# A change to a kernel

A Trainium2 kernel in raw Bass. Each change is traced through the code before it is run; then its result is given, and at the end why.

## The inputs

From the reference program:

~~~python
D_MODEL = 1024
BATCH = 1
SEQ = 1024
DEPTH = 2
N_MIXERS = 3
POOL_WINDOWS = (2, 4, 8, 16)
POOL_GROUPS = len(POOL_WINDOWS)
POOL_GROUP_DIM = D_MODEL // POOL_GROUPS
SGU_CHUNK = 128
SGU_WIDTH = D_MODEL
SGU_HEAD_DIM = 128
SGU_HEADS = SGU_WIDTH // SGU_HEAD_DIM
MLA_HEADS = 16
MLA_Q_LORA = 256
MLA_KV_LORA = 128
MLA_NOPE = 128
MLA_ROPE = 64
MLA_V = 128
ROPE_THETA = 10000.0
Q_BLOCK = 128
D_FF = 4 * D_MODEL
RMS_EPS = 1e-6
LN_EPS = 1e-5
MAX_POS_OFFSET = 4096
N_POOL_LAYERS = len(range(0, DEPTH, N_MIXERS))
N_SGU_LAYERS = len(range(1, DEPTH, N_MIXERS))
N_MLA_LAYERS = len(range(2, DEPTH, N_MIXERS))
DEPTH_2 = 1
GRID_W = 64
HEAD_DIM = 64
D_MIX = D_MODEL
A_HEADS = 8
A_KV_HEADS = 2
B_HEADS = 8
A_WIDTH = A_HEADS * HEAD_DIM
A_KV_WIDTH = A_KV_HEADS * HEAD_DIM
B_WIDTH = B_HEADS * HEAD_DIM
SPLITS = (A_WIDTH, A_KV_WIDTH, A_KV_WIDTH, A_WIDTH, B_WIDTH, B_WIDTH, B_WIDTH, B_WIDTH)
D_IN = sum(SPLITS)
AXIS_DIM = HEAD_DIM // 2
ROPE_PAIRS = AXIS_DIM // 2
def setup_inputs(seed=0):
    out = dict(first_inputs(seed))
    for name, value in second_inputs(seed + 1).items():
        if name != "x":
            out[name + "_2"] = value
    return out
def setup_inputs(seed=0):
    import zlib
    import numpy as np
    out = dict(_drawn_inputs(seed))
    spreads = {}
    factors = {'sgu_ln_g': 4.222,
     'sgu_ln_b': 8.0,
     'sgu_b_s': 2.808,
     'norm_gain_2': 8.0,
     'q_norm_a_2': 8.0,
     'k_norm_a_2': 8.0,
     'na_rpb_2': 35.89,
     'final_norm_gain_2': 7.776}
    for name, (base, spread) in spreads.items():
        noise = np.random.default_rng([zlib.crc32(name.encode()), seed]).standard_normal(out[name].shape)
        drawn = base * np.exp(spread * noise) if base else spread * noise
        out[name] = __import__('jax').numpy.asarray(drawn.astype(out[name].dtype))
    for name, factor in factors.items():
        out[name] = (out[name] * factor).astype(out[name].dtype)
    return out
~~~

## The kernel

This version passes the check below. Parts that the changes do not touch are left out, as marked.

~~~python
import concourse.bass as bass
import numpy as np
from concourse import mybir
F32 = mybir.dt.float32
F32R = mybir.dt.float32r
ALU = mybir.AluOpType
ACT = mybir.ActivationFunctionType
AX_X = mybir.AxisListType.X
P = 128
S = 1024
D = 1024
KT = D // P
NH = 2
H = S // NH
F = 4 * D
UC = 256
UNIT = KT * UC
CHUNKS = F // UC
FT = UC // P
MODS = 6 * KT
# ... lines 21 to 50 left out
STEPS = ("start opening prepare ahead split weights_lo ada mods norm pool up down values normalise_v spatial gates mix "
         "resplit spill project scale_x rotation heads v_a silu plain vals attend_start attend attend_end "
         "finish").split()
class Tally:
    def __init__(self):
        self.n = dict.fromkeys("u w c uc un a d t h b q s st n sp ada mod x g o ol r v v2 vg".split(), 0)
# ... lines 57 to 88 left out
def build(nc, x_in, cols_in, const_in, ada_w, pool_w, sgu_in, sgu_ws, sgu_bs, sgu_out, w1, w2,
# ... lines 90 to 104 left out
    mod = sb("mod", [P, 2, MODS])
# ... lines 106 to 210 left out
    def tile(order, i):
        return (i // KT, i % KT) if order == "down" else (i % 4 // 2, 2 * (i // 4) + i % 2)
    def sums(order, hf):
        return SUM if order == "down" or hf == 0 else SUM2
    def adds(order, i):
        return sum(1 <= tile(order, n)[1] < KT - 1 for n in range(i + 1))
    def complete(order, hf):
        return KT * (hf + 1) if order == "down" else 14 + 2 * hf
    def pooled_tile(n):
        return KT - 2 - n // 2 * 2 + n % 2
    def mod_columns(cc):
        return Dn[:, 0, cc * KT:cc * KT + KT] if cc < 2 else A[:, 0, cc * KT:cc * KT + KT]
    def row_bank(cc, h):
        return PS_ALL[0:1, (2, 4, 0)[cc] + h, :]
# ... lines 225 to 233 left out
    d_ready, d_free = sem("d_ready"), sem("d_free")
# ... lines 235 to 249 left out
    ada_half, ada_sum, mod_done = sem("ada_half"), sem("ada_sum"), sem("mod_done")
# ... lines 251 to 275 left out
    def src_in(w, c):
        return w.rearrange("(k p) n -> p k n", p=P)[:, :, bass.ds(c * UC, UC)]
    def src_values(c, kh):
        return sgu_in.rearrange("(k p) n -> p k n", p=P)[:, 4 * kh:4 * kh + 4, D + c * H:D + (c + 1) * H]
    def src_w2(l, c):
        return w2[l].rearrange("(q p) n -> p q n", p=P)[:, bass.ds(c * FT, FT), :]
    def src_ada(l, cc, q):
        return ada_w[l].rearrange("(k p) n -> p k n", p=P)[:, 2 * q:2 * q + 2, bass.ds(cc * D, D)]
# ... lines 284 to 288 left out
        return [(w, before)] if before else []
    def banks(n):
        tiles = (n + P - 1) // P
        return [(0, 0, tiles // 2), (1, tiles // 2, tiles - tiles // 2)]
    def probs_t(x, u, kind, k, m):
        k += neighbourhood(u % QT)[0] // 2 if kind == "B" else 0
        return x[:, (u // 4) % 2, k:k + m, (u % 4) * P:(u % 4 + 1) * P]
    def key_tiles(kind, g):
        return range(KT) if kind == "A" else range(2 * (g % 2), 2 * (g % 2) + 6)
    def width(kind, u):
        return S if kind == "A" else neighbourhood(u % QT)[1] * GRID
    def nothing(T, *_):
        pass
    def walk(eng, parts):
        do = {**dict.fromkeys(STEPS, nothing), **parts}
        T = Tally()
        def ada(l, cc, q):
            do["ada"](T, l, cc, q)
            T.add(u=1, ada=1)
        def mods(l, cc):
            do["mods"](T, l, cc)
            T.add(mod=1)
        def split(src, kind=None):
            do["split"](T, src)
            if kind != "down":
                do["weights_lo"](T, T.n["u"], T.n["w"], 0, 2)
            T.add(u=1, w=1)
            T.n["uc"], T.n["un"] = T.n["un"], T.n["u"]
        def stores(kind, *args):
            n, dmas = {"heads": lambda what, j, nf: (2 * nf, 2 if what == "q" else 8), "plain": lambda *_: (4, 2),
                       "vals": lambda head, at, n: (QT, 4 if n == P else 2)}[kind](*args)
            for i in range(n):
                T.stored[(T.n["o"] + i) % SLOTS] += dmas
        def step(kind, nxt, counts, *args):
            if nxt is not None:
                split(nxt, kind)
            else:
                T.n["uc"] = T.n["un"]
            do[kind](T, *args)
            if "o" in counts:
                stores(kind, *args)
            T.add(c=1, **counts)
        def norm(which, order="down"):
            do["norm"](T, which, order)
            count_norm(which == 4)
            T.add(b=16, h=16, g=1)
        A4 = dict(a=4, t=4, h=4)
        D16 = dict(d=16)
        def count_norm(dual=False):
            T.add(q=2 * KT, s=0 if dual else 12, st=2 * KT if dual else 4, n=2)
        do["start"](T)
        do["opening"](T)
        T.add(q=KT)
        do["pool"](T)
        T.add(u=21, ada=8, mod=4, w=2, c=1, b=16, g=1, d=16)
        T.n["un"] = T.n["u"]
        def mlp(l, ada_passes):
            def up(par, nxt, first=False):
                step("up", nxt, A4, par, first)
            def down(par, nxt, ahead=4):
                step("down", nxt, D16, mod[:, l, 5 * KT:6 * KT], par, ahead)
            def passes(first, count, with_ada):
                def body(i):
                    for half_pass in range(2):
                        c = 2 * (i + first) + half_pass
                        if with_ada:
                            ada(1, i, 2 * half_pass)
                            ada(1, i, 2 * half_pass + 1)
                        up(1 - half_pass, src_w2(l, c))
                        down(half_pass, src_in(w1[l], c + 2))
                    if with_ada:
                        mods(1, i)
                per = dict(u=4, uc=4, un=4, w=4, c=4, a=8, d=32, t=8, h=8)
                if with_ada:
                    per.update(u=8, uc=8, un=8, ada=4, mod=1)
                T.loop(eng, count, per, body)
            split(src_in(w1[l], 1))
            if ada_passes:
                for q in range(4):
                    ada(0, 5, q)
# ... lines 369 to 378 stand in the diff
        mlp(0, 6)
        step("down", src_values(0, 0), D16, mod[:, 0, 5 * KT:6 * KT], 1, 0, 2)
        do["spill"](T)
        T.add(sp=1)
        norm(2)
        split(src_values(0, 1))
        do["values"](T, 0, range(1))
        T.add(a=1)
        split(src_values(1, 0))
        do["values"](T, 0, range(1, 8))
        T.add(a=7)
        split(src_values(1, 1))
        do["values"](T, 1, range(5))
        T.add(a=5)
        split(src_in(sgu_in, 0))
        do["values"](T, 1, range(5, 8))
        T.add(a=3, c=4)
        do["spatial"](T)
        def mix(j):
            do["mix"](T, j)
            T.add(d=4)
        do["normalise_v"](T)
        for j in range(4):
            do["prepare"](T, j)
            T.add(h=4)
            step("gates", src_in(sgu_in, j + 1) if j < 3 else src_in(sgu_out, 0), dict(a=4), j)
            mix(j)
        do["resplit"](T)
        T.add(h=2 * KT)
        for j in range(4):
            step("project", src_in(sgu_out, j + 1) if j < 3 else src_in(w1[1], 0), dict(d=4),
                 j, mod[:, 1, 2 * KT:3 * KT], j == 0, 3)
        norm(3, "project")
        do["rotation"](T)
        mlp(1, 0)
        step("down", src_in(w_in2, 0), D16, mod[:, 1, 5 * KT:6 * KT], 1, 0, 4)
        do["spill"](T)
        T.add(sp=1)
        norm(4)
        ahead = [src_in(w_in2, c) for c in range(1, 13)] + [src_in(w_out2, c) for c in range(4)] + [LOADED] * 2
        for T.lead in range(2):
            do["ahead"](T, ahead[T.lead])
        T.lead = 2
        def nxt(j):
            return ahead[j + T.lead]
        for j in range(2):
            step("heads", nxt(j), dict(a=4, o=4, ol=4, r=4), "q", j, FT)
        step("heads", nxt(2), dict(a=2, o=2, ol=2, r=2), "k", 0, 1)
        T.add(c=-1)
        do["v_a"](T)
        T.add(a=2)
        do["vals"](T, 0, P, P)
        stores("vals", 0, P, P)
        T.add(c=1, d=8, o=8, ol=8)
        for j in (3, 4):
            step("silu", nxt(j), dict(a=4), j - 3)
        for j in (5, 6):
            step("plain", nxt(j), dict(d=4, o=4, ol=4), "q", 8 + 4 * (j - 5))
        for j in (7, 8):
            step("plain", nxt(j), dict(d=4, o=4, ol=4), "k", 4 + 4 * (j - 7))
        for j in (9, 10):
            step("vals", nxt(j), dict(d=8, o=8, ol=8), 4 + 4 * (j - 9), 0, UC)
        for j in (11, 12):
            step("silu", nxt(j) if j < 12 else None, dict(a=4), 2 + j - 11)
        do["attend_start"](T)
        for kind in "AB":
            def pair(i, first=False, last=False, kind=kind):
                do["attend"](T, kind, i, ("A" if kind == "B" else None) if first else kind, last)
                T.add(v=PAIR, v2=2 * PAIR, vg=4)
            pair(0, first=True)
            T.loop(eng, 2, dict(v=PAIR, v2=2 * PAIR, vg=4), lambda i: pair(i + 1))
            pair(3, last=True)
        do["attend_end"](T)
        split(nxt(12))
        do["resplit"](T)
        T.add(h=2 * KT)
        for j in range(4):
            step("project", nxt(13 + j) if j < 3 else None, dict(d=4), j, ones[:, 0:KT], j == 0, 5)
        do["scale_x"](T)
        count_norm()
        T.add(x=2 * KT)
# ... lines 460 to 462 left out
    def load_head(eng, T, kind, i, e, what, ahead=0):
# ... lines 464 to 489 left out
    with block:
        @block.sync
        def _(sync):
# ... lines 493 to 505 left out
            def pool(T):
                for u in range(21):
                    if u == 8:
                        sync.dma_start(PW[:].rearrange("p (a n) -> p a n", a=KT), src_pool).then_inc(pool_w_loaded, 16)
                    src = src_in(w1[0], 0) if u == 20 else src_ada(0, u // 4, u % 4)
# ... lines 511 to 520 left out
            def spatial(T):
                sync.wait_ge(mod_done, T("mod"))
# ... lines 523 to 607 left out
            def rotation(T):
                sync.wait_ge(d_free, T("d"))
                sync.wait_ge(mod_done, T("mod"))
# ... lines 611 to 618 left out
            walk(sync, dict(start=start, ahead=load, ada=lambda T, l, cc, q: load(T, src_ada(l, cc, q)),
# ... lines 620 to 623 left out
        def _(pool):
# ... lines 625 to 636 left out
            def add_squares(T, order, i):
# ... lines 638 to 645 left out
                else:
                    reach(pool, stat_done, T("st", 2 * hf if order == "down" else 0))
                first = SQ[:, (i - 1) % 2, :] if k == 1 else acc_sum[:]
                nc.gpsimd.tensor_tensor(acc_sum[:], first, SQ[:, i % 2, :], ALU.add).then_inc(sum_done, 1)
            def constant_term():
# ... lines 651 to 656 left out
                pool.wait_ge(mod_done, 1)
                nc.gpsimd.tensor_tensor(shift[:].rearrange("p (g d) -> p g d", d=2),
                                        mod[:, 0, 0:KT].rearrange("p (g d) -> p g d", d=2),
# ... lines 660 to 673 left out
            def down(T, gate, par, ahead, then=None):
                if then not in (None, 4):
                    for i in range(2 * KT):
                        add_squares(T, "down", i)
# ... lines 678 to 754 left out
            walk(pool, dict(start=start, opening=opening, pool=pool_step, down=down,
# ... lines 756 to 758 left out
        def _(act):
# ... lines 760 to 793 left out
            def norm_hi(T, which, n):
                hf, k = n // KT, n % KT
                shift = 0.0 if which == 4 else mod[:, which // 2, (which % 2) * 3 * KT + k:(which % 2) * 3 * KT + k + 1]
                act.wait_ge(tb_ready, T("b", n + 1))
                nc.scalar.activation(Hhi[:, k, half(hf)], NB[:, n % 4, :], ACT.Identity, bias=shift).then_inc(hi_done, 1)
            def completed(T, order, i, at, then):
                act.wait_ge(d_free, at)
                square(T, order, i, then == 4, 6 if then == 1 else 0)
                if order == "down":
# ... lines 803 to 820 left out
            def copy_row(cc):
                act.wait_ge(row_ready, cc + 1)
                act.wait_ge(unit_done, 4 * cc + 4)
                for h in range(2):
                    nc.scalar.activation((rows[0:1, cc, half(h)] if cc < 2 else row2[0:1, 0, half(h)]),
                                         row_bank(cc, h), ACT.Copy).then_inc(row_copied, 1)
# ... lines 827 to 831 left out
            def pool(T):
# ... lines 833 to 842 left out
                act.wait_ge(mod_done, 2)
# ... lines 844 to 851 left out
            def norm(T, which, order):
# ... lines 853 to 857 left out
                for n in range(3 if order == "down" else 0, 2 * KT):
                    norm_hi(T, which, n)
            def down(T, gate, par, ahead, then=None):
                if then is not None:
                    for i in range(2 * KT):
                        completed(T, "down", i, T("d", i + 1), then)
# ... lines 864 to 870 left out
            def up(T, par, first):
                for hf in range(NH):
                    for f in range(FT):
                        i = hf * FT + f
                        act.wait_ge(a_ready, T("a", i + 1))
                        if first and i == 0:
                            act.wait_ge(lo_done, T("h"))
                        reach(act, ta_ready, T("t", i - 1))
                        nc.scalar.activation(TB[:, i % 2, :], up_bank(i, first), ACT.Relu).then_inc(a_free, 1)
                        act.wait_ge(a_free, T("a", i + 1))
                        act.wait_ge(lo_done, T("h", i - 1))
                        nc.scalar.activation(TA[:, i % 2, :], TB[:, i % 2, :], ACT.Square).then_inc(ta_ready, 1)
                        act.wait_ge(ta_ready, T("t", i + 1))
                        nc.scalar.activation(Mhi[:, par, f, half(hf)], TA[:, i % 2, :], ACT.Copy).then_inc(hi_done, 1)
# ... lines 885 to 966 left out
                    nc.scalar.activation(VF[:, hf, :], A[:, hf, :], ACT.Copy).then_inc(a_free, 1)
            def vals(T, head, at, n):
                for i in range(QT):
                    slot = slot_for(T, i)
                    act.wait_ge(d_ready, T("d", i + 1))
                    nc.scalar.activation(OH[:, slot, 0:n], Dn[:, i % 4, 0:n], ACT.Copy).then_inc(out_hi, 1)
            def silu(T, j):
                for i in range(4):
                    hf, f = i // 2, i % 2
                    act.wait_ge(a_ready, T("a", i + 1))
                    act.wait_ge(out_lo, T.n["r"])
                    nc.scalar.activation(X[:, j * FT + f, half(hf)], A[:, i % 2, :], ACT.Silu).then_inc(a_free, 1)
            def exp(T, u, kind, n):
                act.wait_ge(max_done, T("v", u + 1))
                reach(act, t_ready, T("v2", 2 * u - 2))
                scores = SB_[:, 2 * (u % 2):2 * (u % 2) + 2, :].rearrange("p b n -> p (b n)")[:, 0:n]
                if kind == "B":
                    scores = SC[:, u % 2, 0:n]
                nc.scalar.activation(PE_[:, u % 2, 0:n], scores, ACT.Exp, bias=neg_max[:, u % 4:u % 4 + 1],
                                     accum_out=den[:, u % 4:u % 4 + 1]).then_inc(exp_done, 1)
            def probs_hi(T, u, kind):
                for g, first, m in banks(width(kind, u)):
                    act.wait_ge(t_ready, T("v2", 2 * u + g + 1))
                    if u % 4 == 0:
                        reach(act, o_ready, T("vg", u // 4 - 1))
                    nc.scalar.activation(probs_t(PTh, u, kind, first, m), TP[:, g, 0:m * P]
                                         .rearrange("p (k q) -> p k q", q=P), ACT.Copy).then_inc(th_done, 1)
            def lower_half(T, g):
                act.wait_ge(o_ready, T("vg", g + 1))
                reach(act, os_done, T("vg", g - 1))
                nc.scalar.activation(OT[0:HD, g % 2, :], OB[HD:P, g % 2, :], ACT.Copy).then_inc(ot_done, 1)
            def attend(T, kind, i, before, last):
                for u in range(PAIR):
                    for w, k in lagged(u, 8, kind, before):
                        if w % 4 == 3:
                            lower_half(T, w // 4)
                    for w, k in lagged(u, 3, kind, before):
                        probs_hi(T, w, k)
                    for w, k in lagged(u, 1, kind, before):
                        exp(T, w, k, width(k, w))
            def attend_end(T):
                probs_hi(T, -3, "B")
                exp(T, -1, "B", width("B", -1))
                for u in (-2, -1):
                    probs_hi(T, u, "B")
                lower_half(T, -2)
                lower_half(T, -1)
            walk(act, dict(start=start, prepare=prepare, v_a=v_a, split=split, opening=opening,
                           norm=norm, pool=pool, up=up, down=down, values=values, gates=gates,
                           normalise_v=normalise_v, resplit=resplit, project=project, scale_x=scale_x, heads=heads,
                           vals=vals, silu=silu, plain=plain, attend=attend, attend_end=attend_end))
        @block.vector
        def _(dve):
            own = [0]
            def chained(instruction):
                own[0] += 1
                instruction.then_inc(dve_own, 1)
                dve.wait_ge(dve_own, own[0])
            def start(T):
                dve.wait_ge(c_ready, 1)
            def ada(T, l, cc, q, into=None):
                s = T.n["u"] % STAGES
                total = acc if into is None else into
                if q == 0 and into is None:
                    reach(dve, ada_sum, T("mod"))
                dve.wait_ge(stage_in[s], T.fill() * 16)
                reach(dve, unit_done, T("u"))
                if q == 0:
                    nc.vector.tensor_scalar(out=total[:], in0=stage[:, s, 0:D], scalar1=c_act[:, 0:1], scalar2=None,
                                            op0=ALU.mult).then_inc(ada_half, 1)
                else:
                    nc.vector.scalar_tensor_tensor(out=total[:], in0=stage[:, s, 0:D], scalar=c_act[:, 2 * q:2 * q + 1],
                                                   in1=total[:], op0=ALU.mult, op1=ALU.add).then_inc(ada_half, 1)
                dve.wait_ge(ada_half, T("ada", 1))
                nc.vector.scalar_tensor_tensor(out=total[:], in0=stage[:, s, D:2 * D],
                                               scalar=c_act[:, 2 * q + 1:2 * q + 2], in1=total[:], op0=ALU.mult,
                                               op1=ALU.add).then_inc(unit_done, 1)
            def mods(T, l, cc):
                dve.wait_ge(ada_sum, T("mod", 1))
                b = COLS[f"ada_b{l}"][0]
# ... lines 1047 to 1052 stand in the diff
                at = slice(first * UNIT // 2, after * UNIT // 2)
                ins = nc.vector.tensor_tensor(Wlo[:, w % 2, at], stage[:, u % STAGES, at],
                                              Whi[:, w % 2, at].bitcast(F32), ALU.subtract)
                if after == 2:
                    ins.then_inc(unit_done, 1)
            def make_gain(T, which):
                if which == 4:
                    nc.vector.tensor_scalar(out=g_sq[:, :, 0], in0=col("final_g"), scalar1=0.0, scalar2=1.0,
                                            op0=ALU.mult, op1=ALU.add).then_inc(g_sq_ready, 1)
                    nc.vector.tensor_tensor(g_sq[:, :, 1], col("final_g"), col("final_g"),
                                            ALU.mult).then_inc(g_sq_ready, 1)
                    nc.vector.tensor_tensor(gain[:, 4, :], col("final_g"), col("gain2"), ALU.mult).then_inc(gain_ready, 1)
                    return
                l, sc = which // 2, (which % 2) * 3 * KT + KT
                dve.wait_ge(mod_done, T("mod"))
                nc.vector.scalar_tensor_tensor(out=gain[:, which, :], in0=mod[:, l, sc:sc + KT], scalar=1.0,
                                               in1=col(("mix_g", "mlp_g")[which % 2] + str(l)), op0=ALU.add,
                                               op1=ALU.mult).then_inc(gain_ready, 1)
            def invert(T, hf, dual=False):
                if dual:
                    dve.wait_ge(stat_done, T("st", complete("down", hf)))
                    reach(dve, std_ready, T("n", hf))
                    dve.wait_ge(std1_ready, hf + 1)
                    nc.vector.tensor_scalar(out=both[:], in0=pair_of(hf, 0), scalar1=EPS, scalar2=None,
                                            op0=ALU.mult).then_inc(dve_own, 1)
                    own[0] += 1
                    dve.wait_ge(dve_own, own[0])
                    nc.vector.tensor_tensor(both[:], both[:], pair_of(hf, 1), ALU.add) \
                        .then_inc(both_ready, 1)
                dve.wait_ge(std_ready, T("n", hf + 1))
                reach(dve, rstd_ready, T("n", hf))
                nc.vector.reciprocal(rstd[:], std[:]).then_inc(rstd_own, 1)
            def opening(T):
                dve.wait_ge(const_loaded, 16)
                for hf in range(NH):
                    dve.wait_ge(x_std, hf + 1)
                    nc.vector.reciprocal(std1[:, hf, :], std1[:, hf, :]).then_inc(x_rstd, 1)
            def normed(n):
                k = pooled_tile(n)
                for hf, bank in enumerate((B7, B6)):
                    dve.wait_ge(x_spread, hf + 1)
                    if n >= 2:
                        reach(dve, po_ready, n - 1)
                    nc.vector.scalar_tensor_tensor(out=PH[:, n % 2, PAD + hf * H:PAD + (hf + 1) * H],
                                                   in0=X[:, k, half(hf)], scalar=0.5 if k < 2 else 1.0, in1=bank,
                                                   op0=ALU.mult, op1=ALU.mult).then_inc(tb_ready, 1)
            def pooled_pair(n):
                k, x = pooled_tile(n), PH[:, n % 2]
                dve.wait_ge(tb_ready, 2 * n + 2)
                nc.vector.tensor_tensor(PO[:, k, 1:S], x[:, PAD:PAD + S - 1], x[:, PAD + 1:PAD + S], ALU.subtract)
                nc.vector.tensor_tensor(PO[:, k, 0:1], x[:, PAD:PAD + 1], x[:, PAD:PAD + 1],
                                        ALU.subtract).then_inc(po_ready, 1)
            def pooled(n):
                k = pooled_tile(n)
                group, last, reach_back = k // 2, PH[:, n % 2, :], 1
                dve.wait_ge(set_ready, 6)
                dve.wait_ge(tb_ready, 2 * n + 2)
                for j in range(group + 1):
                    chained(nc.vector.tensor_tensor(PS[:, j % 2, PAD:], last[:, PAD:],
                                                    last[:, PAD - reach_back:PAD + S - reach_back], ALU.add))
                    last, reach_back = PS[:, j % 2, :], 2 * reach_back
                chained(nc.vector.scalar_tensor_tensor(out=PO[:, k, :], in0=last[:, PAD:],
                                                       scalar=1.0 / WINDOWS[group], in1=PH[:, n % 2, PAD:],
                                                       op0=ALU.mult, op1=ALU.subtract))
                chained(nc.vector.tensor_tensor(PF[:], last[:, PAD:PAD + 16],
                                                con("invc")[:, group * 16:(group + 1) * 16], ALU.mult))
                nc.vector.tensor_tensor(PO[:, k, 0:16], PF[:], PH[:, n % 2, PAD:PAD + 16],
                                        ALU.subtract).then_inc(po_ready, 1)
            def first_mods(count, *columns):
                dve.wait_ge(ada_sum, count)
                for cc in columns:
                    at = slice(cc * KT, (cc + 1) * KT)
                    ins = nc.vector.tensor_tensor(mod[:, 0, at], mod_columns(cc), col("ada_b0")[:, at], ALU.add)
                ins.then_inc(mod_done, 1)
            def pool(T):
                for n in range(6):
                    normed(n)
                    pooled(n)
                    if n == 4:
                        first_mods(1, 0, 1)
                        T.add(mod=1)
                        make_gain(T, 0)
                        T.add(mod=-1)
# ... lines 1136 to 1143 left out
                dve.wait_ge(mod_done, 2)
                chained(nc.vector.tensor_tensor(pg[:], mod[:, 0, 2 * KT:3 * KT], col("pool_scale"), ALU.mult))
# ... lines 1146 to 1156 left out
                T.add(mod=2)
                mods(T, 0, 3)
                add_pooled(3)
                T.add(mod=1)
                mods(T, 0, 4)
                T.add(u=-20, ada=-8, mod=-3)
# ... lines 1163 to 1182 left out
            def norm_lo(T, which, n):
                hf, k = n // KT, n % KT
                shift = 0.0 if which == 4 else mod[:, which // 2, (which % 2) * 3 * KT + k:(which % 2) * 3 * KT + k + 1]
# ... lines 1186 to 1198 left out
            def norm(T, which, order):
                begun = 3 if order == "down" else 0
# ... lines 1201 to 1210 left out
            def up(T, par, first):
                for hf in range(NH):
                    for f in range(FT):
                        split_lo(T, hf * FT + f, Mlo[:, par, f, half(hf)], Mhi[:, par, f, half(hf)])
# ... lines 1215 to 1228 left out
            def down(T, gate, par, ahead, then=None):
                add_to_x(T, gate, then, split_at=(4, 6))
# ... lines 1231 to 1449 left out
            walk(dve, dict(start=start, prepare=prepare, ada=ada, mods=mods, weights_lo=weights_lo,
                           opening=opening, norm=norm, pool=pool, up=up, down=down, values=values,
# ... lines 1452 to 1454 left out
        def _(pe):
# ... lines 1456 to 1465 left out
            def ada(T, l, cc, q):
                pass
            def mods(T, l, cc, total=None):
                pe.wait_ge(unit_done, T("u"))
                reach(pe, mod_done, T("mod"))
                sums_of = mod_columns(cc) if T.n["mod"] in (2, 3) else B6[:, 0:KT]
# ... lines 1472 to 1489 left out
            def both_stats(T, i):
                hf, k = tile("down", i)
# ... lines 1492 to 1504 left out
            def completed(T, i, then):
                if i == 2:
                    reach(pe, mod_done, T("mod"))
# ... lines 1508 to 1510 left out
                elif i == 9:
                    first_seven(T, "down", 0)
                elif i == 10:
                    eighth(T, "down", 0)
# ... lines 1515 to 1517 left out
            def ada_rows(u):
                cc, q = u // 4, u % 4
# ... lines 1520 to 1524 left out
                for k in range(2):
                    for h in range(2):
                        ins = nc.tensor.matmul(row_bank(cc, h), c_act[:, 2 * q + k:2 * q + k + 1],
# ... lines 1528 to 1532 left out
            def turn_rows(cc):
                pe.wait_ge(row_copied, 2 * cc + 2)
                row = rows[0:1, cc] if cc < 2 else row2[0:1, 0]
                for j in range(KT):
                    ins = nc.tensor.matmul(mod_columns(cc)[:, j:j + 1], row[:, j * P:(j + 1) * P], ones[0:1, 0:1],
# ... lines 1538 to 1570 left out
            def pool_group(T, j):
                g = 3 - j
                for i in range(4):
# ... lines 1574 to 1581 left out
                    if n == 13:
                        T.add(u=20, mod=3)
                        mods(T, 0, 4, acc2)
                        T.add(u=-20, mod=-3)
# ... lines 1586 to 1590 left out
            def pool(T):
# ... lines 1592 to 1594 left out
                pe.wait_ge(mod_done, 1)
# ... lines 1596 to 1598 left out
                T.add(u=16, mod=2)
                mods(T, 0, 3)
                T.add(u=-16, mod=-2)
                pool_group(T, 2)
                pool_group(T, 3)
            def up(T, par, first=False):
                pe.wait_ge(unit_done, T("uc"))
                for hf in range(NH):
                    if first:
                        for k in range(KT):
                            pe.wait_ge(lo_done, T("h", hf * KT + k + 1 - 2 * KT))
                            for f in range(FT):
                                tile_of_up(T, hf, f, k, True)
                        continue
                    for f in range(FT):
                        reach(pe, a_free, T("a", hf * FT + f - A_BANKS + 1))
                        for k in range(KT):
                            tile_of_up(T, hf, f, k, False)
# ... lines 1617 to 1621 left out
            def down(T, gate, par, ahead, then=None):
                pe.wait_ge(unit_done, T("uc"))
                for hf in range(NH):
                    for k in range(KT):
                        i = hf * KT + k
                        reach(pe, d_free, T("d", i - D_BANKS + 1))
                        for f in range(FT):
                            if i == 0:
                                pe.wait_ge(lo_done, T("h", -ahead))
                            ins = product(Dn[:, i % D_BANKS, :], weights(T, f * D + k * P),
                                          (Mhi[:, par, f, half(hf)], Mlo[:, par, f, half(hf)]), f == 0, f == FT - 1)
                        ins.then_inc(d_ready, 1)
                        if then is not None:
                            completed(T, i, then)
# ... lines 1636 to 1845 left out
            walk(pe, dict(start=start, v_a=v_a, ada=ada, mods=mods, opening=opening, norm=norm,
                          pool=pool, up=up, down=down, spatial=spatial, values=values, gates=up, mix=mix,
                          project=project, scale_x=scale_x, heads=heads, vals=vals,
                          silu=lambda T, j: up(T, 0), plain=plain, attend_start=attend_start,
# ... lines 1850 to 1882 left out
def kernel(**inputs):
# ... lines 1884 to 1887 left out
    arrays = {
# ... lines 1889 to 1900 left out
        "w1": g["mlp_w1"],
# ... lines 1902 to 1915 left out
~~~

## The check

Each version is built for the chip and then run in the instruction-level simulator with its race detector on. The run must end, and the outputs must be finite and agree with the reference within bounds. A version can fail by a data race, a semaphore race, a deadlock, NaN or inf, wrong values, a read of memory that it has not written, or a refusal by the build. The simulator fills memory that was never written with NaN and refuses most reads of bytes that still belong to an earlier tile.

## Change 1, to the kernel above

~~~diff
--- before.py
+++ after.py
@@ -369,10 +369,14 @@
             do["up"](T, 0, True)
             T.add(c=1, **A4)
             if ada_passes:
-                T.n["un"] = T.n["u"]
+                up(1, src_w2(l, 0))
                 mods(0, 5)
-                passes(0, ada_passes, True)
-            passes(ada_passes, CHUNKS // 2 - 1 - ada_passes, False)
+                down(0, src_in(w1[l], 2))
+                up(0, src_w2(l, 1))
+                down(1, src_in(w1[l], 3))
+                passes(1, ada_passes, True)
+            else:
+                passes(0, CHUNKS // 2 - 1, False)
             up(1, src_w2(l, CHUNKS - 2))
             down(0, src_w2(l, CHUNKS - 1))
         norm(1, "project")
@@ -1047,6 +1051,8 @@
                 sums_of = mod_columns(cc) if T.n["mod"] in (2, 3) else B6[:, 0:KT]
                 nc.vector.tensor_tensor(mod[:, l, bass.ds(cc * KT, KT)], sums_of,
                                         cols[:, bass.ds(cc * KT + b, KT)], ALU.add).then_inc(mod_done, 1)
+                if (l, cc) == (0, 5):
+                    dve.wait_ge(mod_done, T("mod", 1))
             def weights_lo(T, u, w, first, after):
                 if first == 0:
                     dve.wait_ge(w_hi, T("w", 1 + w - T.n["w"]))
~~~

### Trace

1. Hunks, in order.
 - `mlp`, ada branch: `T.n["un"] = T.n["u"]` goes. The first pass (c=0,1) is written out without `ada(1, ...)`, with `mods(0, 5)` between `up(1, ...)` and `down(0, ...)`; the loop becomes `passes(1, ada_passes, True)`. This touches units, weight slots, B6, `acc`, `unit_done`, `ada_sum` and `mod_done`.
 - Other branch: `passes(0, CHUNKS // 2 - 1, False)`.
 - Vector `mods`: a wait on `mod_done` for (0,5).

2. Chunk coverage. CHUNKS = 4096/256 = 16, so CHUNKS//2-1 = 7. Layer 0 formerly ran 6 passes with ada plus 1 without. It now runs one written-out pass plus 6 looped ones. Written out: w2 0, w1 2, w2 1, w1 3. Loop with first=1: i=0 gives c=2,3 and loads w1 4,5; i=3 gives c=8,9; i=5 gives c=12,13 and loads w1 14,15. The tail takes w2 14 and 15. `ada(1, i, ...)` still covers i=0..5. For layer 1, ada_passes is 0 and 7 passes run, as before. Every chunk occurs once.

3. Does losing `un = u` release PE too early? Let U be the unit count before `split(src_in(w1[l], 1))`. That split sets un=U+1; four adas bring u to U+5. `up(1, src_w2(l, 0))` splits: uc=un=U+1, then u=un=U+6. PE waits `unit_done` ≥ U+1. Vector increments it in program order: `weights_lo` for unit U gives U+1, and the adas follow. U+1 therefore already means that w1 chunk 1 has its low half. `T.n["un"], T.n["u"]` inside `split` closes this. The next `down(0)` gets uc=U+6, which covers w2 0.

4. Do the loop counts start correctly? The body adds 4 adas and 4 splits: u=8, w=4, c=4. At its end un=u and uc=u-1, so a steady loop needs un=u at entry. Entry now follows `down(1, src_in(w1[l], 3))`, whose split leaves un=u=U+9 and uc=U+8. That matches `uc=8, un=8`; the removed line is replaced by the splits themselves. Slots: w%2 sees four more weights at entry. The layer-1 loop advances u by 4 under `u % STAGES`, so a shift of 4 is equally aligned. `T.loop` is left out, and the verdict uses only the printed deltas.

5. `mods(0, 5)` on PE. It waits `unit_done` ≥ T("u") = U+6, where formerly U+5 sufficed. The sixth is w2 0's low half. Vector issues it in `split`, before the body of that `up`, so it never stands behind Vector's own wait on `ada_sum`. Vector then does the `split_lo` work, fed by ACT, fed by PE's matmuls; PE reaches `mods` afterwards and increments `ada_sum`. No cycle.

6. Is `acc` or B6 overwritten meanwhile? The next ada with q==0 is `ada(1, i, 0)` in the loop, after `mods`, and has `reach(dve, ada_sum, T("mod"))`. B6: mod is 4 here, so `sums_of` is `B6[:, 0:KT]`. `row_bank` gives bank starts 2, 4 and 0 for Dn, Dn and A; with four Dn banks, A is 0–1 and Dn 2–5, so ordinary up and down keep off bank 6. The first up's `up_bank` is left out, but the move only puts another up, with its `a_free` waits, ahead of the write. Loop mods have `reach(pe, mod_done, T("mod"))` before B6 is written again.

7. Is the gate read before it is written? `down(0, ...)` passes `mod[:, l, 5 * KT:6 * KT]` to `add_to_x` on Vector, now almost directly behind the write. The Trainium skill's Vector page says that the drain alone does not make a same-engine read-after-write safe, and that a semaphore does. The new `dve.wait_ge(mod_done, T("mod", 1))` supplies it. Value: the pool step ends with mod=4 after four increments (two `first_mods`-style waits at 1 and 2, then mods 3 and 4); (0,5) makes 5 and the wait asks for 5. Met by its own increment.

8. Does the new condition misfire in the loop? `(1, i) == (0, 5)` differs at its first member, so i is not decisive. For cc=3,4 it is false.

9. Do down's own waits survive? PE's `T("h", -4)` after `up(1)` asks for the first up's four low tiles, which belong to par 0, the one `down(0)` reads. `down(1)` after `up(0)` reads par 1, written by `up(1)`. The order alternates as in the loop.

10. Weighing: no fault is found. The riskiest access is the gate read in the first `down(0)`, closed by the added `mod_done` wait. Unseen `split` and `T.loop` bodies leave a small doubt. The forecast is that the version passes.

Verdict before the run: it passes the check (chance of passing: 88 in 100).

### Result

The version passed the check. It also gave the right result on a Trainium2 chip.

## Why change 1 passed

A near version failed with a data race:

~~~text
RaceCondition: Single-core race (core 0)
READ(mod_55) without proper synchronization with prior op WRITE(mod_55) which is DVE instruction #152, but this READ is only synchronized with DVE instructions through #149.
Prior Instruction I-4929 : DVE TensorTensor wait:S[ada_sum]>=5 out=[dt.float32@mod_55_set+40:[[96, 128], [1, 8]]] in=[dt.float32@banks_set+3072:[[4096, 128], [1, 8]], dt.float32@cols_49_set+48:[[186, 128], [1, 8]]] op=AluOpType.add  update:S[mod_done]++1
[cut]
~~~

From that version to this one:

~~~diff
--- before.py
+++ after.py
@@ -1052,4 +1052,6 @@
                 nc.vector.tensor_tensor(mod[:, l, bass.ds(cc * KT, KT)], sums_of,
                                         cols[:, bass.ds(cc * KT + b, KT)], ALU.add).then_inc(mod_done, 1)
+                if (l, cc) == (0, 5):
+                    dve.wait_ge(mod_done, T("mod", 1))
             def weights_lo(T, u, w, first, after):
                 if first == 0:
~~~

The riskiest place is the first `down(0, src_in(w1[l], 2))`, because the layer-0 gate `mod[:, l, 5 * KT:6 * KT]` is now needed almost directly behind the Vector write in `mods(0, 5)`.

In the earlier kernel the first two `ada` calls and the first `up` of the first loop pass came between them. The `ada(1, i, ...)` calls issue a later Vector instruction and then run `dve.wait_ge(ada_half, T("ada", 1))`, which likely ordered the gate write. The written-out pass has no ada there, and its `up(1, src_w2(l, 0))` now stands before `mods(0, 5)`.

The added `dve.wait_ge(mod_done, T("mod", 1))` replaces that order. The pool step leaves mod at 4, so it waits for 5, the increment of this very write.

The near version lacks only these two lines. Its message names the write: `ada_sum>=5`, offset 40 = 5 × 8 in `mod`, 8 columns, update of `mod_done`, DVE #152; the read was synchronized only through #149. The part of the message shown does not print the reader's engine; it is likely the gate operand of `add_to_x` on Vector, whose body is left out.

The deciding rule is in the Vector skill page: the drain does not make a same-engine read-after-write safe, and a semaphore does. The message shows the checker enforcing order here.

The trace in hindsight. Step 7 decided it: it found the short distance between gate write and gate read and closed it with the added wait, with the count 5 that the message's `ada_sum>=5` matches. 

Step 6 took its placing of A and Dn in banks 0–5 from `row_bank`, which indexes `PS_ALL`, so that placing is an inference. The near message's source offset 3072 = 6 × 512 does confirm bank 6 for the sum.

Steps 4, 5 and 7 rested partly on left-out bodies: `T.loop`, the PE increment of `ada_sum`, and `add_to_x`. The pass settles those doubts for this version.

To carry over. When instructions that carried waits are moved from between a Vector write and a Vector read of the same bytes, check that a wait that covers the write (for example on that write's own increment, or on that of a later Vector compute instruction) or an explicit drain still stands before the read.
